# A change to a kernel

A Trainium2 kernel in raw Bass for eight cores. Each change is traced through the code before it is run; then its result is given, and at the end why.

## The inputs

From the reference program:

~~~python
D_MODEL = 1024
BATCH = 1
SEQ = 256
DEPTH = 4
DEC_BATCH = 1
DEC_SEQ = 512
PAST_LEN = 128
N_MIXERS = 3
N_A = (DEPTH + 2) // 3
N_B = (DEPTH + 1) // 3
N_C = DEPTH // 3
W_TOK = D_MODEL
N_MEM = 256
MEM_HEADS = 4
MEM_HEAD_DIM = 64
W_MEM = MEM_HEADS * MEM_HEAD_DIM
W_BRANCH = W_TOK + W_MEM
CONV_WIDTH = 31
RWKV_HEAD = 64
RWKV_HEADS = W_TOK // RWKV_HEAD
RANK_W = 64
RANK_A = 64
P_B = 3 * W_TOK + RANK_W + RANK_A
NA_HEAD_DIM = 64
NA_HEADS = W_TOK // NA_HEAD_DIM
GRID_W = 64
WIN_R = 8
WIN_C = 16
IN_A = 2 * W_TOK + W_MEM + W_BRANCH
IN_B = P_B + W_MEM + W_BRANCH
IN_C = 3 * W_TOK + W_MEM + W_BRANCH
RMS_EPS = 1e-6
LN_EPS = 1e-5
GN_EPS = 64e-5
DECAY_SCALE = math.exp(-0.5)
NEG_INF = -1e30
kernel_name = "hybrid_conv_rwkv7_natten_encoder"
_drawn_inputs = setup_inputs
def setup_inputs(seed: int = 0) -> dict:
    key = jax.random.key(seed)
    ks = jax.random.split(key, 32)
    f32 = jnp.float32
    def nrm(k, shape, scale):
        return jax.random.normal(k, shape, f32) * scale
    D = D_MODEL
    return {
        "x_prompt": nrm(ks[0], (BATCH, SEQ, D), 1.0),
        "x_sample": nrm(ks[1], (DEC_BATCH, DEC_SEQ, D), 1.0),
        "mem_prompt": nrm(ks[2], (BATCH, N_MEM, D), 1.0),
        "mem_sample": nrm(ks[3], (DEC_BATCH, N_MEM, D), 1.0),
        "pre_norm": 1.0 + nrm(ks[4], (DEPTH, D), 0.02),
        "post_norm": 1.0 + nrm(ks[5], (DEPTH, D), 0.02),
        "mem_norm": 1.0 + nrm(ks[6], (DEPTH, D), 0.02),
        "w_mem_kv": nrm(ks[7], (DEPTH, D, 2 * W_MEM), D ** -0.5),
        "a_w_in": nrm(ks[8], (N_A, D, IN_A), D ** -0.5),
        "a_conv_w": nrm(ks[9], (N_A, CONV_WIDTH, W_TOK), CONV_WIDTH ** -0.5),
        "a_conv_b": nrm(ks[10], (N_A, W_TOK), 0.02),
        "a_ln_g": 1.0 + nrm(ks[11], (N_A, W_TOK), 0.02),
        "a_ln_b": nrm(ks[12], (N_A, W_TOK), 0.02),
        "a_w_out": nrm(ks[13], (N_A, W_BRANCH, D), W_BRANCH ** -0.5),
        "b_w_in": nrm(ks[14], (N_B, D, IN_B), D ** -0.5),
        "b_mu": jax.random.uniform(ks[15], (N_B, 2, P_B), f32),
        "b_w0": nrm(ks[16], (N_B, 2, W_TOK), 0.5),
        "b_w_up": nrm(ks[17], (N_B, 2, RANK_W, W_TOK), 0.5 * RANK_W ** -0.5),
        "b_a0": nrm(ks[18], (N_B, 2, W_TOK), 0.3),
        "b_a_up": nrm(ks[19], (N_B, 2, RANK_A, W_TOK), 0.5 * RANK_A ** -0.5),
        "b_k_k": 0.85 + nrm(ks[20], (N_B, W_TOK), 0.05),
        "b_k_a": 1.0 + nrm(ks[21], (N_B, W_TOK), 0.05),
        "b_r_k": nrm(ks[22], (N_B, RWKV_HEADS, RWKV_HEAD), 0.1),
        "b_ln_g": 1.0 + nrm(ks[23], (N_B, W_TOK), 0.02),
        "b_ln_b": nrm(ks[24], (N_B, W_TOK), 0.02),
        "b_w_out": nrm(ks[25], (N_B, W_BRANCH, D), W_BRANCH ** -0.5),
        "c_w_in": nrm(ks[26], (N_C, D, IN_C), D ** -0.5),
        "c_rpb": nrm(ks[27], (N_C, NA_HEADS, 2 * WIN_R - 1, 2 * WIN_C - 1), 0.1),
        "c_w_out": nrm(ks[28], (N_C, W_BRANCH, D), W_BRANCH ** -0.5),
    }
def setup_inputs(seed=0):
    import zlib
    import numpy as np
    out = dict(_drawn_inputs(seed))
    spreads = {}
    factors = {'mem_norm': 8.0,
     'b_k_k': 21.907,
     'b_ln_g': 3.752,
     'b_ln_b': 7.703,
     'a_ln_g': 3.343,
     'a_ln_b': 4.075,
     'c_rpb': 8.0}
    for name, (base, spread) in spreads.items():
        noise = np.random.default_rng([zlib.crc32(name.encode()), seed]).standard_normal(out[name].shape)
        drawn = base * np.exp(spread * noise) if base else spread * noise
        out[name] = __import__('jax').numpy.asarray(drawn.astype(out[name].dtype))
    for name, factor in factors.items():
        out[name] = (out[name] * factor).astype(out[name].dtype)
    return out
~~~

## The kernel

This version passes the check below. Parts that the changes do not touch are left out, as marked.

~~~python
import math
from contextlib import ExitStack
import concourse.bass as bass
import numpy as np
from concourse import mybir
F32 = mybir.dt.float32
F32R = mybir.dt.float32r
ACT = mybir.ActivationFunctionType
ALU = mybir.AluOpType
AX_X = mybir.AxisListType.X
P = 128
D = 1024
KD = D // P
KB = (D + 256) // P
PART_LAYERS = (1, 2)
PART, REST = KD, KB - KD
N = 512
MEM = 256
TAPS = 31
HALO = TAPS // 2
CONV_TAPS = ((19, 12, 0), (15, 4, 12))
PE_TAPS = max(t[2] for t in CONV_TAPS)
# ... lines 23 to 27 left out
GROUP_CORES = (3, 5)
LOCAL_OUT = 104
L = LOCAL_OUT + 2 * HALO
WINDOWS = max(GROUP_CORES)
QT = L // 2
QT_ROWS = (slice(0, 64), slice(64, QT))
KINDS = (0, 1, 2, 0)
LAYERS = len(KINDS)
WIDTH = (N, N, L, L)
ROWS = (P, P, QT, QT)
MEM_UNITS = [2 * w // r for w, r in zip(WIDTH, ROWS)]
MEM_FIRST = [sum(MEM_UNITS[:l]) for l in range(LAYERS + 1)]
# ... lines 40 to 42 left out
C = 64
# ... lines 44 to 49 left out
APAR = TAPS + 3
NEG = -1e30
RING = 4
PLAIN_OUT = 1
# ... lines 54 to 61 stand in the diff
PERIODS = 8 * QUADS + 1
PREPS = 16
PE_PLAN = ({"F2": "p", "T0": "p", "B1": "Kpp", "B2": "Bpp", "B3": "upp", "B4": "pp", "B5": "pp"},
# ... lines 65 to 76 left out
FIRST_GAP = (10, 0, 0, 8)
GATE_GAPS = []
for l, u in enumerate(MEM_UNITS):
# ... lines 80 to 85 stand in the diff
PREPARED = 6
GN_DONE = 3
PAIR_TILES = {0: 2, 1: 3, 2: 3}
BETWEEN = [[("mem", 0)], [("q", 0)], [("mem", 1)], [("q", 1)], [("mem", 2)], [("q", 2)], [("mem", 3)], [("q", 3)]]
TAP_PARTS = (5, 4, 3)
MEAN_BEHIND = 3
# ... lines 92 to 96 left out
def weight_tiles():
# ... lines 98 to 102 left out
    for l, kind in enumerate(KINDS):
        q = [(l, "q", m, 0) for m in range(4)]
        gates = [(l, "gates", g, 0) for g in range(8)]
        behind, late = 8 - GATES_BEHIND[l], 8 - GATES_LATE[l]
# ... lines 107 to 124 left out
class Serial:
    def __init__(self, eng):
        self.eng, self.count = eng, {}
    def go(self, sem, ins):
        ins.then_inc(sem, 1)
        self.count[sem.name] = self.count.get(sem.name, 0) + 1
    def do(self, sem, ins):
        self.go(sem, ins)
        self.settle(sem)
    def settle(self, sem):
        self.eng.wait_ge(sem, self.count[sem.name])
def trunk_kernel(nc, x, mem, w_mem, w_a, w_b, w_c, w_out, gains, a_par, b_par, lora_up, bias,
# ... lines 137 to 141 left out
    with ctx:
        def sem(name):
            return ctx.enter_context(nc.semaphore(name))
        def sb(name, *shape, stack=ctx, dtype=F32):
            return stack.enter_context(nc.sbuf_tensor(name, [P, *shape], dtype))
        ps = ctx.enter_context(nc.psum_tensor("ps", [P, 8, 512], F32))
        xn = sb("xn", KD, N)
# ... lines 149 to 153 left out
        guard = sb("guard", 2)
        ident, ones, bones = square[:, 0, :], square[:, 1, :], square[:, 2, :]
        region = ExitStack()
        xT = sb("xT", KD, N, stack=region)
        sq = sb("sq", 2, N, stack=region)
        rstd = sb("rstd", N, stack=region)
        memr = sb("memr", KD, MEM, stack=region)
        memn = sb("memn", KD, MEM, stack=region)
        loc_x = sb("loc_x", KD, L, stack=region)
        loc_n = sb("loc_n", KD, L, stack=region)
# ... lines 164 to 166 left out
        z_out = sb("z_out", KD, N, stack=region)
# ... lines 168 to 171 left out
        mq = sb("mq", 2, N, stack=region)
# ... lines 173 to 180 left out
        z_pad = sb("z_pad", 2, N + 2 * HALO, stack=conv)
        z_tap = sb("z_tap", TAP_RING, N, stack=conv)
        z_pool = sb("z_pool", 2, N, stack=conv)
        diag = sb("diag", 2, PE_TAPS, P, stack=conv)
# ... lines 185 to 233 left out
        sq_ready, sq_used, guarded, log_taken, root, kept_rows, scaled, normed, picked = (sem(n) for n in
# ... lines 235 to 239 left out
        glu_done, conv_done, diag_done, conv_ps = (sem(n) for n in ("glu_done", "conv_done", "diag_done", "conv_ps"))
        conv_taps = [sem("conv_even"), sem("conv_odd")]
        tap_ready, tap_added, pool_sum = sem("tap_ready"), sem("tap_added"), sem("pool_sum")
        mean_done, centred, lsq_ready, lsq_used, l_log, l_root, l_scaled, l_silu, l_gated = (sem(n) for n in
# ... lines 244 to 254 left out
            ("c_r", "c_rt", "c_u", "c_ut", "c_s", "c_st", "c_y", "c_yt", "c_aged"))
        g_mean, g_centred, g_sq, g_var, eps_in, g_log, g_root, g_done = (sem(n) for n in
            ("g_mean", "g_centred", "g_sq", "g_var", "eps_in", "g_log", "g_root", "g_done"))
        hi_w, lo_w, hi_br, lo_br = (sem(n) for n in ("hi_w", "lo_w", "hi_br", "lo_br"))
        part_added, rest_done = sem("part_added"), sem("rest_done")
        block = ctx.enter_context(nc.Block())
        def conv_bank(i):
            return 3 if i % 2 == 0 else 7
        taps_before = [8 * sum(t[1] for t in CONV_TAPS[:la]) for la in range(2)]
        adds_before = [8 * sum(t[1] - 1 for t in CONV_TAPS[:la]) for la in range(2)]
        conv_ps_before = [8 * sum(t[2] > 0 for t in CONV_TAPS[:la]) for la in range(2)]
# ... lines 266 to 271 stand in the diff
        def out_norm(l):
            return 2 * l + 2
        def branch(k):
# ... lines 275 to 285 left out
        LEVEL_BANK, CHAIN_BANK, TURN_BANK, Y_AT = (2, 5), (3, 6), (4, 7), 3 * C
# ... lines 287 to 291 left out
        def _(sp):
            quarter = [slice(KD // QUARTERS * n, KD // QUARTERS * (n + 1)) for n in range(QUARTERS)]
            for n, blocks in enumerate(quarter):
                sp.dma_start(xT[:, blocks, :], x[:, blocks, :]).then_inc(x_in[n], 16)
# ... lines 296 to 301 left out
            def source(l, name, i, s):
                kind = KINDS[l]
                body, first = {0: (w_a, 28 * (l // 3)), 1: (w_b, 0), 2: (w_c, 0)}[kind]
# ... lines 305 to 308 left out
                src, at = {"mem": (w_mem, 4 * l + at), "out": (w_out, 8 * l + at), "part": (w_out, 8 * l + at)}.get(
                    name, (body, first + at))
                return src[at] if name == "out" else src[at][:, 0:KD * P]
            def before(l, name, i, s):
                kind = KINDS[l]
# ... lines 314 to 317 left out
                if name == "gates" and i == 0 and kind == 1:
                    sp.wait_ge(normed, 8 * in_norm(l) + 8)
                    sp.dma_start(spill, xT[:, :, :]).then_inc(x_spilled, 16)
# ... lines 321 to 323 left out
            def after(l, name, i, s):
                kind = KINDS[l]
                if (l, name, i, s) == (0, "pairs", 1, 1):
                    sp.dma_start(keep[:, :], valid).then_inc(keep_in, 16)
                if name == "pairs" and s == 2 and kind == 1:
                    if i:
                        sp.wait_ge(up_done, 4 * i)
                    else:
                        sp.wait_ge(gated[0], MEM_FIRST[l + 1])
                        sp.wait_ge(x_spilled, 48)
                        for dst, src in ((bpar[:, :], b_par), (reset[:, :], scan_c), (mask[:, :, :], scan_window),
                                         (level[:, :, :, :], level_c)):
                            sp.dma_start(dst, src).then_inc(bpar_in, 16)
                    sp.dma_start(up[:, :, :], lora_up[i]).then_inc(up_in, 16)
                if name == "pairs" and s == 2 and kind == 2:
                    if i:
                        sp.wait_ge(bm_ready, i)
                    for rows in QT_ROWS:
                        sp.dma_start(na_bias[rows, :, :, :].rearrange("p t h k -> p (t h k)"), bias[i][rows]).then_inc(bias_in, 16)
                if name == "pairs" and (i, s) == (0, 1) and kind == 2:
                    for rows in QT_ROWS:
                        sp.dma_start(na_mask[rows, :, :], na_window[rows]).then_inc(mask_in, 16)
                if name == "rest" and i == 1 and kind == 1:
                    sp.wait_ge(g_done, 8 * GN_DONE)
                    sp.dma_start(xT[:, :, :], spill).then_inc(x_back, 16)
                    sp.dma_start(memr[:, :, :], spill_mem).then_inc(mem_back, 16)
                    sp.dma_start(mk_mv[:, 0, :, :], spill_kv).then_inc(kv_back, 16)
                    sp.dma_start(keep[:, :], valid).then_inc(keep_in, 16)
                    sp.dma_start(keep_here[:, :], here).then_inc(keep_in, 16)
            for n, (l, name, i, s) in enumerate(order):
# ... lines 354 to 363 left out
                sp.dma_start(dst, src).then_inc(ring_in[slot], 16)
# ... lines 365 to 370 left out
        def _(pe):
# ... lines 372 to 390 left out
                def fill(n):
                    for _ in range(n):
                        next(steps, None)
                return fill
            def value_steps(l, i):
# ... lines 396 to 398 left out
                for c in range(4):
                    for k in range(KD):
                        ins = mm(ps[:, n % 2, c * P:(c + 1) * P], xn[:, k, c * P:(c + 1) * P], ring[:, n % RING, k * P:(k + 1) * P],
                                 start=k == 0, stop=k == KD - 1)
                        if k == KD - 1 and c == 3:
                            ins.then_inc(cols_done, 1)
# ... lines 405 to 409 left out
            def out_tile(l, i):
# ... lines 411 to 413 left out
                if n not in split_no:
                    pe.wait_ge(ring_in[n % RING], 16 * (n // RING + 1))
                    for k in range(KB):
                        if i == 0 and branch(k) < KD:
                            pe.wait_ge(l_gated, 8 * (l // 3) + branch(k) + 1)
                        ins = mm(dst, ring[:, n % RING, k * P:(k + 1) * P], br[:, branch(k), 0:w], start=k == 0, stop=k == KB - 1)
                    ins.then_inc(cols_done, 1)
# ... lines 421 to 423 left out
                for part, (a, b, ready) in enumerate(((w_hi, br_hi, hi_br), (w_hi, br_lo, lo_br), (w_lo, br_hi, None))):
                    if ready is None:
                        pe.wait_ge(lo_w, j + 1)
                    for k in range(KB):
                        if j == 0 and ready is not None:
                            pe.wait_ge(ready, k + 1)
                        ins = mm(dst, a[:, j % 2, k * P:(k + 1) * P], b[:, branch(k), 0:w],
                                 start=part == k == 0, stop=part == 2 and k == KB - 1)
                ins.then_inc(cols_done, 1)
            def part_steps(l, done):
                w = WIDTH[l]
                for i in range(8):
                    n = num[l, "part", i, 0]
                    for k in range(PART):
# ... lines 438 to 442 left out
                        ins = mm(ps[:, n % 2, 0:w], ring[:, n % RING, k * P:(k + 1) * P], br[:, branch(k), 0:w],
                                 start=k == 0, stop=k == PART - 1)
                        if k == PART - 1:
                            ins.then_inc(cols_done, 1)
                        yield
            def rest_tile(l, i):
# ... lines 449 to 454 left out
                for k in range(REST):
                    at = (t * REST + k) * P
                    ins = mm(ps[:, 2 + t, 0:w], ring[:, n % RING, at:at + P], br[:, branch(PART + k), 0:w],
                             start=k == 0, stop=k == REST - 1)
                ins.then_inc(rest_done if t < 3 else cols_done, 1)
            def sum_steps(q, w):
                if q:
                    pe.wait_ge(log_taken, q)
                for k in range(KD):
                    pe.wait_ge(sq_ready, 8 * q + k + 1)
                    mm(ps[:, 6, 0:w], ones, sq[:, k % 2, 0:w], start=k == 0, stop=k == KD - 1).then_inc(sq_used, 1)
# ... lines 466 to 469 left out
            def memory_steps(l):
                for i in range(2):
                    yield from project_steps(l, "mem", i, 0, memn, MEM, None if i else (mem_scaled, l))
                for i in range(2, 4):
# ... lines 474 to 476 left out
                    for c in range(2):
                        for k in range(KD):
                            ins = mm(ps[:, n % 2, c * P:(c + 1) * P], memn[:, k, c * P:(c + 1) * P],
                                     ring[:, n % RING, k * P:(k + 1) * P], start=k == 0, stop=k == KD - 1)
                            if k == KD - 1 and c == 1:
                                ins.then_inc(cols_done, 1)
                            if k % 2 == 1:
                                yield
# ... lines 485 to 491 stand in the diff
                    s_mm(u).then_inc(sc_done[a], 1)
                chunks = 4 if a else 2
                score(0)
# ... lines 495 to 500 stand in the diff
                        pe.wait_ge(gated[a], u * 2)
                    for h in range(2):
                        for c in range(chunks):
                            at = (h * chunks + c) * P
                            ins = nc.tensor.transpose(turned(h, c), exps[0:rows, u % 2, at:at + P], ident[0:rows, 0:rows])
                    ins.then_inc(tp_done[a], 1)
                    fill(gaps[2 * u + 1])
                    pe.wait_ge(pt_done[a], first + u + 1)
                    v_ready(u)
                    if u and not a:
                        pe.wait_ge(gated[a], first + u)
                    for h in range(2):
                        for c in range(chunks):
                            at = (h * chunks + c) * rows
                            ins = mm(ps[64 * h:64 * h + 64, 5, AV_AT:AV_AT + rows], v_of(u, h, c),
                                     probs_t[:, at:at + rows], start=c == 0, stop=c == chunks - 1)
                    ins.then_inc(av_done[a], 1)
            pe.wait_ge(const_in, 48)
            sum_squares(in_norm(0), N)
            sum_squares(mem_norm, MEM)
            for l in range(LAYERS):
                kind, w, rows = KINDS[l], WIDTH[l], ROWS[l]
                src = x_of(l)[1]
                if kind == 2:
# ... lines 525 to 531 stand in the diff
                if kind == 0:
                    la = l // 3
                    def taps(i):
                        pe_taps = CONV_TAPS[la][2]
                        if not pe_taps:
                            return
                        pe.wait_ge(glu_done, 9 * la + i + 2)
                        pe.wait_ge(diag_done, diag_before[la] + (i + 1) * pe_taps)
                        if i >= 2:
                            pe.wait_ge(conv_done, 8 * la + i - 1)
                        for n in range(pe_taps):
                            at = TAPS - pe_taps + n
                            ins = mm(ps[:, conv_bank(i), 0:w], diag[:, i % 2, n, :], z_pad[:, i % 2, at:at + w],
                                     start=n == 0, stop=n == pe_taps - 1)
                        ins.then_inc(conv_ps, 1)
# ... lines 547 to 553 stand in the diff
                                memory_tiles(KD)
                            else:
                                project(l, "q", m, 0, src, w)
                    for i in range(8):
                        for s in range(2):
                            project(l, "pairs", i, s, src, w, (normed, in_norm(l)) if i == s == l == 0 else None)
                        if i:
                            taps(i - 1)
                        if l == 0:
# ... lines 563 to 586 stand in the diff
                    pe.wait_ge(kv_back, 16)
                mk, mv = memory_of(l)
                tiles = w // rows
                def mem_scores(u):
# ... lines 591 to 597 stand in the diff
                    hp = u // tiles
# ... lines 599 to 605 stand in the diff
                        i, t = u // 2, u % 2
                        pe.wait_ge(cols_taken, num[l, "pairs", i, 0] + 1)
                        for h in range(2):
                            r = slice(64 * h, 64 * h + 64)
                            ins = mm(ps[0:QT, score_bank(u) + h, 0:N], na_q[r, i % 2, t * QT:(t + 1) * QT], na_k[r, i % 2, :],
                                     start=True, stop=True)
                        return ins
                    def na_steps():
                        for i in range(2, 8):
                            yield from project_steps(l, "pairs", i, 1, xn, N)
                            yield from value_steps(l, i)
                            yield from project_steps(l, "pairs", i, 0, loc_n, L)
                        yield from part_steps(l, lambda p: pe.wait_ge(gated[1], 4 * p + 4))
# ... lines 619 to 624 left out
                elif kind == 1:
# ... lines 626 to 631 left out
                    def lora_up(k):
# ... lines 633 to 635 left out
                        for b in range(2):
                            r = slice(64 * b, 64 * b + 64)
                            mm(outs_[b], up[r, d, :], tw[r, d, :], start=True, stop=True).then_inc(up_done, 1)
                    def key_norm(k):
                        pe.wait_ge(kk_sq, k + 1)
                        out = turn_bank(0, (kk_max, k + 1))
                        mm(out, bones, tmp[:, :], start=True, stop=True).then_inc(kk_ss, 1)
                    def bonus_sum(k):
                        pe.wait_ge(bon_in, k + 1)
                        out = turn_bank(1, (bon_done, k + 1))
                        mm(out, bones, bon[:, :], start=True, stop=True).then_inc(bon_ps, 1)
                    def group_mean(p):
                        pe.wait_ge(c_yt, 4 * p + 4)
                        out = turn_bank(1, (g_centred, p + 1))
                        mm(out, bones, ysum[:, p % 2, :], start=True, stop=True).then_inc(g_mean, 1)
                    def group_var(p):
                        pe.wait_ge(g_sq, p + 1)
                        out = turn_bank(1, (g_log, p + 1))
                        mm(out, bones, g_tmp[:, :], start=True, stop=True).then_inc(g_var, 1)
                    def period(g, gap):
# ... lines 656 to 660 left out
                        def heads(out, lhs, rhs_, **kw):
                            for b in range(2):
                                r = slice(64 * b, 64 * b + 64)
                                ins = mm(out[r], lhs[r], rhs_[r], **kw)
                            return ins
                        def each(d, at, lhs, rhs_, sem_):
                            for c in range(QUAD):
                                ins = heads(ps[:, LEVEL_BANK[d], at + c * C:at + (c + 1) * C], lhs[:, c, :], rhs_[:, c, :],
                                            start=True, stop=True)
                            ins.then_inc(sem_, 1)
                        def tokens(rows, d, c):
                            first = quad_at(d, qn) + c * C
                            return rows[:, p % 2, d, first:first + C]
                        def past(rows, d, c):
                            first = quad_at(d, qh) + c * C
                            return rows[:, ph % 3, d, first:first + C]
                        def pairs(out, d, rows):
                            for c in range(QUAD):
                                first = quad_at(d, qn) + c * C
                                ins = heads(out[:, c * P:(c + 1) * P].rearrange("p (x t) -> p x t", x=2),
                                            tokens(rows, d, c), ar[:, p % 3, d, :, first:first + C], start=True, stop=True)
                            ins.then_inc(q_pairs, 1)
# ... lines 683 to 871 left out
        def _(act):
# ... lines 873 to 905 left out
            def taker(takes):
                count, at = [0], [0]
                def after(n):
                    count[0] += n
                    while at[0] < len(takes) and takes[at[0]][0] <= count[0]:
                        takes[at[0]][1]()
                        at[0] += 1
                return after
            def attention_units(a, first, n, rows, src, turned, after, gaps):
                keys = 512 if a else 256
                def exp(u):
                    act.wait_ge(sc_max[a], first + u + 1)
                    for h in range(2):
                        a_.do(ex_done[a], f(exps[0:rows, u % 2, h * keys:(h + 1) * keys], src(u, h), ACT.Exp,
                                            bias=stat[0:rows, u % 2, h:h + 1], accum_out=stat[0:rows, u % 2, 2 + h:3 + h]))
                exp(0)
                for u in range(n):
                    if u + 1 < n:
                        if u >= 1:
                            act.wait_ge(tp_done[a], first + u)
                        exp(u + 1)
                    after(gaps[2 * u])
                    act.wait_ge(tp_done[a], first + u + 1)
                    if u >= 1:
                        act.wait_ge(av_done[a], first + u)
                    dst, from_ = turned
                    a_.do(pt_done[a], f(dst, from_, ACT.Copy))
                    after(gaps[2 * u + 1])
            act.wait_ge(guarded, 2)
            squares(in_norm(0), xT, N, lambda k: act.wait_ge(x_in[k * QUARTERS // KD], 16))
            mean_root(in_norm(0), N)
            squares(mem_norm, memr, MEM, lambda k: act.wait_ge(mem_in[k * QUARTERS // KD], 16))
            mean_root(mem_norm, MEM)
            for l in range(LAYERS):
                kind, w, rows = KINDS[l], WIDTH[l], ROWS[l]
# ... lines 941 to 958 left out
                if kind == 0:
                    la = l // 3
                    first_tap, count, pe_taps = CONV_TAPS[la]
                    act.wait_ge(apar_in, 16 * (la + 1))
                    def tap_products(i, which):
                        act.wait_ge(glu_done, 9 * la + i + 2)
                        for n in which:
                            at, c = taps_before[la] + i * count + n, first_tap + n
                            old = i * count + n - TAP_RING
                            if old >= 0:
                                act.wait_ge(tap_added, adds_before[la] + old // count * (count - 1) + max(old % count, 1))
                            a_.go(tap_ready, f(z_tap[:, at % TAP_RING, 0:w], z_pad[:, i % 2, c:c + w], ACT.Copy,
                                               scale=apar[:, i * APAR + c:i * APAR + c + 1]))
                    for i in range(8):
                        if i >= 2 and pe_taps:
                            act.wait_ge(conv_ps, conv_ps_before[la] + i - 1)
# ... lines 975 to 977 left out
                        act.wait_ge(glu_done, 9 * la + max(i, 1))
# ... lines 979 to 985 left out
                        else:
                            one, two, _ = TAP_PARTS
# ... lines 988 to 997 left out
                            if i:
                                tap_products(i - 1, range(one + two, count))
                def take_out(i):
                    return lambda: take(l, "part", i, 0, out_now[:, i, 0:w], ACT.Copy)
                def take_gate(i):
                    return lambda: take(l, "gates", i, 0, br[:, i, 0:w], ACT.Silu)
                fillers = [take_gate(i) for i in range(8 - GATES_BEHIND[l])]
# ... lines 1005 to 1034 stand in the diff
                        take_pair(p, 0)()
                    after = taker([(NA_STEPS * (p - 2) + KD * (n + 1), take_pair(p, s))
                                   for p in range(2, 8) for n, s in enumerate((1, 2, 0))] +
                                  [(6 * NA_STEPS + KD * (i + 1), take_out(i)) for i in range(8)])
                    attention_units(1, 0, 16, QT, lambda u, h: scores[0:QT, u % 2, h * N:(h + 1) * N],
                                    (probs_t[:, :].rearrange("p (h k) -> p h k", h=2), ps[:, 4:6, 0:4 * QT]), after, NA_GAPS)
                elif kind == 1:
# ... lines 1042 to 1092 left out
                    def period(g, gap):
# ... lines 1094 to 1099 left out
                        def turned(n, dst):
# ... lines 1101 to 1240 left out
        def _(pool):
# ... lines 1242 to 1251 left out
            for l in range(LAYERS):
# ... lines 1253 to 1270 left out
                elif KINDS[l] == 2:
                    pool.wait_ge(mask_in, 32)
                    pool.wait_ge(picked, 2 * (WINDOWS + 1))
# ... lines 1274 to 1280 left out
                elif KINDS[l] == 1:
                    pool.wait_ge(gated[0], MEM_FIRST[l + 1])
# ... lines 1283 to 1349 left out
        def _(dve):
            v_ = Serial(dve)
            ve = nc.vector
            stt = ve.scalar_tensor_tensor
            def norm(q, w, k_op, kept=None):
                dve.wait_ge(root, q + 1)
                if kept is not None:
                    v_.do(kept_rows, ve.tensor_tensor(rstd[:, 0:w], rstd[:, 0:w], kept, ALU.mult))
                for k in range(KD):
                    k_op(k)
                v_.settle(normed)
            def scale_by(row, src, dst, w):
                def k_op(k):
# ... lines 1363 to 1375 stand in the diff
                    v_.go(sc_max[a], ve.tensor_reduce(out=stat[0:rows, u % 2, 0:2], in_=src,
                                                      op=ALU.max, axis=AX_X, negate=True))
                def gate_(u):
                    dve.wait_ge(av_done[a], first + u + 1)
                    gate(u)
                top(0)
# ... lines 1382 to 1387 stand in the diff
                        heads(exps, u), heads(exps, u),
# ... lines 1389 to 1397 stand in the diff
                        a, b = max(at, 0), min(at + L, N)
                        part = dst[:, :, a - at:b - at]
                        v_.do(picked, stt(part, src[:, :, a:b], pick_c[:, c:c + 1], part, ALU.mult, ALU.add))
            v_.go(guarded, ve.memset(guard[:, 0:1], RMS_EPS))
            v_.go(guarded, ve.memset(guard[:, 1:2], LN_EPS))
            dve.wait_ge(const_in, 48)
            norm(in_norm(0), N, scale_by(0, xT, xn, N))
            norm(mem_norm, MEM, lambda k: v_.go(normed, ve.tensor_tensor(memr[:, k, :], memr[:, k, :], rstd[:, 0:MEM], ALU.mult)))
            for l in range(LAYERS):
                kind, w, rows = KINDS[l], WIDTH[l], ROWS[l]
                x_now, out_now = x_of(l)
                if kind == 0:
                    la = l // 3
                    dve.wait_ge(apar_in, 16 * (la + 1))
                    own, count, pe_taps = CONV_TAPS[la]
                    v_.do(glu_done, ve.memset(z_pad[:, :, :], 0.0))
                    def add_others(i):
                        dst = z_out[:, i, 0:w]
                        dve.wait_ge(tap_added, adds_before[la] + (i + 1) * (count - 1))
                        last = ve.tensor_tensor(dst, dst, z_pool[:, i % 2, 0:w], ALU.add)
                        if pe_taps:
                            v_.do(pool_sum, last)
                            dve.wait_ge(conv_ps, conv_ps_before[la] + i + 1)
                            last = ve.tensor_tensor(dst, dst, ps[:, conv_bank(i), 0:w], ALU.add)
                        v_.do(conv_done, last)
                    for i in range(8):
                        def tap(c):
                            return apar[:, i * APAR + c:i * APAR + c + 1]
                        def at(c):
                            return z_pad[:, i % 2, c:c + w]
                        dve.wait_ge(cols_taken, num[l, "pairs", i, 1] + 1)
                        if i >= 2:
                            dve.wait_ge(tap_ready, taps_before[la] + (i - 1) * count)
                            if pe_taps:
                                dve.wait_ge(conv_ps, conv_ps_before[la] + i - 1)
                        v_.do(glu_done, ve.tensor_tensor(at(HALO), z_in[:, i % 2, 0:w], z_gate[:, i % 2, 0:w], ALU.mult))
                        dst, even, odd = z_out[:, i, 0:w], ps[:, TAP_BANK, 0:w], ps[:, TAP_BANK + 1, 0:w]
                        last_even = (own - 1) // 2 * 2
                        v_.go(conv_taps[0], ve.tensor_scalar(even, at(0), tap(0), tap(TAPS), ALU.mult, ALU.add))
                        v_.go(conv_taps[1], ve.tensor_scalar(odd, at(1), tap(1), None, ALU.mult))
                        for c in range(2, own):
# ... lines 1439 to 1441 left out
                            v_.go(conv_taps[c % 2], stt(new, at(c), tap(c), old, ALU.mult, ALU.add))
                        v_.settle(conv_taps[0])
                        v_.settle(conv_taps[1])
# ... lines 1445 to 1465 stand in the diff
                        dve.wait_ge(hi_br, k + 1)
                        b = branch(k)
                        v_.go(lo_br, ve.tensor_tensor(br_lo[:, b, :], br[:, b, :], br_hi[:, b, :], ALU.subtract))
                    for k in range(KD):
                        dve.wait_ge(l_silu, 8 * la + k + 1)
                        dst = br[:, k, 0:w]
                        v_.go(l_gated, ve.tensor_tensor(dst, dst, z_out[:, k, 0:w], ALU.mult))
# ... lines 1473 to 1475 left out
                elif kind == 2:
                    def na_bias_of(u):
                        i, t = u // 2, u % 2
                        dve.wait_ge(bm_ready, i + 1)
                        return na_bm[0:QT, i % 2, t, :, :]
                    def na_gate(u):
                        i, t = u // 2, u % 2
                        for h in range(2):
                            r = slice(64 * h, 64 * h + 64)
# ... lines 1485 to 1491 stand in the diff
                        one_minus_ka[:, :].unsqueeze(2), bpar[:, 0:8 * BPAR].rearrange("p (k c) -> p k c", c=BPAR)[:, :, KA:KA + 1],
                        -1.0, 1.0, ALU.mult, ALU.add))
                    for d in range(2):
                        dve.wait_ge(lora_shift, d + 1)
                        v_.do(lora_mix, stt(tw[:, d, :], tw[:, d, :], bpar[:, 8 * BPAR + d:8 * BPAR + d + 1],
                                            lora[:, 1:1 + N], ALU.mult, ALU.add))
# ... lines 1498 to 1537 left out
                    def keys(k):
# ... lines 1539 to 1748 left out
    at = np.arange(L) + c * LOCAL_OUT - HALO
# ... lines 1750 to 1755 left out
    bias = rpb.reshape(8, 2, 15, 31)[:, :, dr, dc].reshape(8, 2, 2, QT, N).transpose(0, 3, 2, 1, 4)
# ... lines 1757 to 1771 left out
        rows = np.concatenate([a["a_conv_w"][j], a["a_conv_b"][j:j + 1], a["a_ln_g"][j:j + 1], a["a_ln_b"][j:j + 1]], 0)
# ... lines 1773 to 1775 left out
    rows = [mu[d, n * D:(n + 1) * D] for d in range(2) for n in range(3)]
    rows += [a["b_w0"][0, 0], a["b_w0"][0, 1], a["b_a0"][0, 0], a["b_a0"][0, 1], a["b_k_k"][0], a["b_k_a"][0],
             a["b_r_k"][0].reshape(-1), a["b_ln_g"][0], a["b_ln_b"][0]]
    rows = np.stack(rows).reshape(BPAR, KD, P).transpose(2, 1, 0).reshape(P, -1)
# ... lines 1780 to 1812 left out
~~~

## The check

Each version is built for the chip and then run in the instruction-level simulator with its race detector on. The run must end, and the outputs must be finite and agree with the reference within bounds. A version can fail by a data race, a semaphore race, a deadlock, NaN or inf, wrong values, a read of memory that it has not written, or a refusal by the build. The simulator fills memory that was never written with NaN and refuses most reads of bytes that still belong to an earlier tile. The race detector takes semaphore waits and drains, with what follows from them, as order. Queue order serves between TensorE's matmuls and transposes, except in the row-tile case below; on another engine it does not order a compute instruction's write after an earlier compute instruction's read, whatever the distance. It also counts as data races, when nothing orders them, two engines on one PSUM bank and 32-partition quadrant, reads included; two matmuls from different row tiles of one tiling mode into one bank and quadrant; and two Pool instructions in which different Q7 cores both read or both write the same 16 partitions, the cores being counted from each operand's start partition. A wait on an engine's compute instruction covers its earlier compute instructions. Most reads of SBUF or PSUM bytes last written under another tensor's name are refused, padding included.

## Change 1, to the kernel above

~~~diff
--- before.py
+++ after.py
@@ -54,8 +54,8 @@
 AV_AT = 384
 def share(total, parts):
     return [total * (n + 1) // parts - total * n // parts for n in range(parts)]
-GATES_AHEAD = (3, 0, 2, 4)
-GATES_WITHIN = (1, 0, 0, 2)
+GATES_AHEAD = (3, 0, 2, 0)
+GATES_WITHIN = (1, 0, 0, 0)
 GATES_BEHIND = (0, 4, 0, 0)
 GATES_LATE = (0, 3, 0, 0)
 BEHIND_STEPS = share((GATES_BEHIND[1] - GATES_LATE[1] + 3) * KD, 8)
@@ -80,6 +80,7 @@
     steps = (8 - GATES_AHEAD[l] - GATES_WITHIN[l] - GATES_BEHIND[l] + 4 * (l == 0)) * KD - FIRST_GAP[l]
     first, *others = share(steps, 2 * u)
     GATE_GAPS.append([first + FIRST_GAP[l]] + others)
+GATE_GAPS[3] = [2 * KD, 2 * KD, 2 * KD, KD, KD, KD, KD, 0]
 NA_STEPS = 3 * KD
 NA_GAPS = [5] * 12 + [6] * 12 + [10] * 4 + [9] * 4
 LAST_STEPS = (8, 14)
@@ -266,6 +267,14 @@
         diag_before = [8 * sum(t[2] for t in CONV_TAPS[:la]) for la in range(2)]
         def score_bank(u):
             return 2 if u % 2 == 0 else 6
+        def mem_scores_at(l, u):
+            if l == 3:
+                return ps[0:ROWS[l], 2:7:4, u % 2 * MEM:(u % 2 + 1) * MEM]
+            return ps[0:ROWS[l], score_bank(u):score_bank(u) + 2, 0:MEM]
+        def mean_bank(l):
+            return 3 if l == 3 else 2
+        def spread_bank(l):
+            return 7 if l == 3 else 4
         mem_norm = 1
         def in_norm(l):
             return 2 * l + 1 if l else 0
@@ -485,7 +494,7 @@
             def memory(l):
                 for _ in memory_steps(l):
                     pass
-            def attention_units(a, first, n, rows, s_mm, turned, v_ready, v_of, fill, gaps):
+            def attention_units(a, first, n, rows, s_mm, turned, v_ready, v_of, fill, gaps, scored=lambda: None):
                 def score(u):
                     if u >= 2:
                         pe.wait_ge(ex_done[a], (first + u - 1) * 2)
@@ -495,6 +504,8 @@
                 for u in range(n):
                     if u + 1 < n:
                         score(u + 1)
+                    if u == 0:
+                        scored()
                     fill(gaps[2 * u])
                     pe.wait_ge(p_done[a], first + u + 1)
                     if a and u:
@@ -525,7 +536,7 @@
                     for p in range(2):
                         project(l, "pairs", p, 1, xn, N, None if p else (normed, in_norm(l)))
                         values(l, p)
-                    pe.wait_ge(picked, 2 * (WINDOWS + 1))
+                    pe.wait_ge(picked, WINDOWS + 1)
                 if l:
                     for i in range(4):
                         project(l, "q", i, 0, src, w, None if i or kind == 2 else (normed, in_norm(l)))
@@ -547,7 +558,7 @@
                     memory_tiles = filler(memory_steps(0))
                     def mean_of(k):
                         pe.wait_ge(conv_done, 8 * la + k + 1)
-                        return mm(ps[:, 2, 0:w], ones, z_out[:, k, 0:w], start=k == 0, stop=k == KD - 1)
+                        return mm(ps[:, mean_bank(l), 0:w], ones, z_out[:, k, 0:w], start=k == 0, stop=k == KD - 1)
                     def between(i):
                         for name, m in BETWEEN[i]:
                             if name == "mem":
@@ -563,24 +574,42 @@
                             between(i)
                             if i >= MEAN_BEHIND:
                                 mean_of(i - MEAN_BEHIND)
-                    taps(7)
+                    if l == 0:
+                        taps(7)
+                def spread_steps():
+                    for k in range(KD):
+                        pe.wait_ge(lsq_ready, 8 * la + k + 1)
+                        mm(ps[:, spread_bank(l), 0:w], ones, sq[:, k % 2, 0:w], start=k == 0, stop=k == KD - 1).then_inc(lsq_used, 1)
+                        yield
+                def mean_steps():
+                    for k in range(KD):
+                        ins = mean_of(k)
+                        if k == KD - 1:
+                            ins.then_inc(mean_done, 1)
+                        yield
                 def gate_steps(which):
                     for i in which:
                         yield from project_steps(l, "gates", i, 0, src, w)
                 def attention_filler():
+                    if l == 3:
+                        yield from gate_steps(range(2))
+                        yield from mean_steps()
+                        yield from gate_steps(range(2, 3))
+                        yield from spread_steps()
+                        yield from gate_steps(range(3, 8))
+                        return
                     yield from gate_steps(range(8 - GATES_BEHIND[l]))
                     if l == 0:
                         yield from memory_steps(1)
                 fill = filler(attention_filler())
                 fill(GATES_AHEAD[l] * KD)
-                if kind == 0:
-                    for k in range(0 if l else 8 - MEAN_BEHIND, KD):
+                if l == 0:
+                    for k in range(8 - MEAN_BEHIND, KD):
                         ins = mean_of(k)
                     ins.then_inc(mean_done, 1)
                     fill(GATES_WITHIN[l] * KD)
-                    for k in range(KD):
-                        pe.wait_ge(lsq_ready, 8 * la + k + 1)
-                        mm(ps[:, 4, 0:w], ones, sq[:, k % 2, 0:w], start=k == 0, stop=k == KD - 1).then_inc(lsq_used, 1)
+                    for _ in spread_steps():
+                        pass
                 pe.wait_ge(cols_taken, num[l, "q", 3, 0] + 1)
                 pe.wait_ge(cols_taken, num[l, "mem", 3, 0] + 1)
                 if l == 2:
@@ -591,7 +620,7 @@
                     hp, t = u // tiles, u % tiles
                     for h in range(2):
                         r = slice(64 * h, 64 * h + 64)
-                        ins = mm(ps[0:rows, score_bank(u) + h, 0:MEM], mq[r, hp, t * rows:(t + 1) * rows], mk[r, hp, :],
+                        ins = mm(mem_scores_at(l, u)[:, h, :], mq[r, hp, t * rows:(t + 1) * rows], mk[r, hp, :],
                                  start=True, stop=True)
                     return ins
                 def mem_v(u, h, c):
@@ -599,7 +628,7 @@
                     return mv[:, c, (2 * hp + h) * 64:(2 * hp + h + 1) * 64]
                 attention_units(0, MEM_FIRST[l], MEM_UNITS[l], rows, mem_scores,
                                 lambda h, c: ps[:, 4, (2 * h + c) * rows:(2 * h + c + 1) * rows],
-                                lambda u: None, mem_v, fill, GATE_GAPS[l])
+                                lambda u: None, mem_v, fill, GATE_GAPS[l], (lambda: taps(7)) if l == 3 else lambda: None)
                 pe.wait_ge(gated[0], MEM_FIRST[l + 1])
                 if kind == 2:
                     def na_scores(u):
@@ -1005,30 +1034,36 @@
                 if l == 0:
                     fillers += [take_memory(1, i) for i in range(4)]
                 after = taker([(KD * (i + 1), t) for i, t in enumerate(fillers)])
-                if l == 0:
-                    tap_products(7, range(count))
-                elif kind == 0:
-                    after(2 * KD)
-                    tap_products(7, range(count))
-                    after(-2 * KD)
-                after(GATES_AHEAD[l] * KD)
-                if kind == 0:
+                def spread_squares():
                     for k in range(KD):
                         act.wait_ge(centred, 8 * la + k + 1)
                         if k >= 2:
                             act.wait_ge(lsq_used, 8 * la + k - 1)
                         a_.do(lsq_ready, f(sq[:, k % 2, 0:w], z_out[:, k, 0:w], ACT.Square))
-                    after(GATES_WITHIN[l] * KD)
+                def spread_root():
                     act.wait_ge(lsq_used, 8 * (la + 1))
-                    a_.do(l_log, f(rstd[:, 0:w], ps[:, 4, 0:w], ACT.Ln, scale=1.0 / D, bias=guard[:, 1:2]))
+                    a_.do(l_log, f(rstd[:, 0:w], ps[:, spread_bank(l), 0:w], ACT.Ln, scale=1.0 / D, bias=guard[:, 1:2]))
                     a_.do(l_root, f(rstd[:, 0:w], rstd[:, 0:w], ACT.Exp, scale=-0.5))
+                def swish():
                     for k in range(KD):
                         act.wait_ge(l_scaled, 8 * la + k + 1)
                         b = k * APAR + TAPS
                         a_.do(l_silu, f(z_out[:, k, 0:w], z_out[:, k, 0:w], ACT.Silu, scale=apar[:, b + 1:b + 2],
                                         bias=apar[:, b + 2:b + 3]))
+                if kind == 0:
+                    tap_products(7, range(count))
+                if l == 3:
+                    g0, g1, g2, g3, g4, g5, g6, g7 = fillers
+                    after = taker([(KD, g0), (2 * KD, g1), (4 * KD, g2), (4 * KD, spread_squares), (5 * KD, spread_root), (6 * KD, g3),
+                                   (7 * KD, g4), (8 * KD, g5), (9 * KD, g6), (9 * KD, swish), (10 * KD, g7)])
+                after(GATES_AHEAD[l] * KD)
+                if l == 0:
+                    spread_squares()
+                    after(GATES_WITHIN[l] * KD)
+                    spread_root()
+                    swish()
                 attention_units(0, MEM_FIRST[l], MEM_UNITS[l], rows,
-                                lambda u, h: ps[0:rows, score_bank(u) + h, 0:MEM],
+                                lambda u, h: mem_scores_at(l, u)[:, h, :],
                                 (probs_t[:, 0:4 * rows], ps[:, 4, 0:4 * rows]), after, GATE_GAPS[l])
                 if kind == 2:
                     for p in range(2):
@@ -1363,13 +1398,13 @@
                     v_.go(normed, stt(dst[:, k, 0:w], src[:, k, 0:w], gain[:, row * KD + k:row * KD + k + 1],
                                       rstd[:, 0:w], ALU.mult, ALU.mult))
                 return k_op
-            def attention_units(a, first, n, rows, bias_of, gate):
+            def attention_units(a, first, n, rows, scores_of, bias_of, gate, ahead_of=lambda u: None, behind=lambda u: None):
                 keys = 512 if a else 256
                 def heads(buf, u):
                     return buf[0:rows, u % 2, 0:2 * keys].rearrange("p (h k) -> p h k", h=2)
                 def top(u):
                     dve.wait_ge(sc_done[a], first + u + 1)
-                    src = ps[0:rows, score_bank(u):score_bank(u) + 2, 0:keys]
+                    src = scores_of(u)
                     if bias_of:
                         v_.do(sc_biased[a], ve.tensor_tensor(heads(scores, u), src, bias_of(u), ALU.add))
                         src = heads(scores, u)
@@ -1382,6 +1417,7 @@
                 for u in range(n):
                     if u + 1 < n:
                         top(u + 1)
+                    ahead_of(u)
                     dve.wait_ge(ex_done[a], (first + u + 1) * 2)
                     v_.do(p_inv[a], ve.reciprocal(stat[0:rows, u % 2, 4:6], stat[0:rows, u % 2, 2:4]))
                     v_.go(p_done[a], ve.tensor_tensor(
@@ -1389,9 +1425,10 @@
                         stat[0:rows, u % 2, 4:6].unsqueeze(2).to_broadcast([rows, 2, keys]), ALU.mult))
                     if u:
                         gate_(u - 1)
+                    behind(u)
                 gate_(n - 1)
             def pick_window():
-                for src, dst in ((xT, loc_x), (xn, loc_n)):
+                for src, dst in ((xn, loc_n), (xT, loc_x)):
                     v_.do(picked, ve.memset(dst[:, :, :], 0.0))
                     for c in range(WINDOWS):
                         at = c * LOCAL_OUT - HALO
@@ -1445,21 +1482,31 @@
                         v_.do(conv_taps[0], ve.tensor_tensor(dst, dst, odd, ALU.add))
                         if i:
                             add_others(i - 1)
-                    add_others(7)
-                    dve.wait_ge(mean_done, la + 1)
-                    for k in range(KD):
-                        v = z_out[:, k, 0:w]
-                        v_.do(centred, stt(v, ps[:, 2, 0:w], -1.0 / D, v, ALU.mult, ALU.add))
-                    dve.wait_ge(l_root, la + 1)
-                    for k in range(KD):
-                        v_.go(l_scaled, ve.tensor_tensor(z_out[:, k, 0:w], z_out[:, k, 0:w], rstd[:, 0:w], ALU.mult))
+                    def centre_all():
+                        dve.wait_ge(mean_done, la + 1)
+                        for k in range(KD):
+                            v = z_out[:, k, 0:w]
+                            v_.do(centred, stt(v, ps[:, mean_bank(l), 0:w], -1.0 / D, v, ALU.mult, ALU.add))
+                    def scale_all():
+                        dve.wait_ge(l_root, la + 1)
+                        for k in range(KD):
+                            v_.go(l_scaled, ve.tensor_tensor(z_out[:, k, 0:w], z_out[:, k, 0:w], rstd[:, 0:w], ALU.mult))
+                    if l == 0:
+                        add_others(7)
+                        centre_all()
+                        scale_all()
                 dve.wait_ge(cols_taken, num[l, "q", 3, 0] + 1)
                 tiles = w // rows
                 def mem_gate(u):
                     hp, t = u // tiles, u % tiles
                     dst = br[:, KD + hp, t * rows:(t + 1) * rows]
                     v_.go(gated[0], ve.tensor_tensor(dst, dst, ps[:, 5, AV_AT:AV_AT + rows], ALU.mult))
-                attention_units(0, MEM_FIRST[l], MEM_UNITS[l], rows, None, mem_gate)
+                if l == 3:
+                    attention_units(0, MEM_FIRST[l], MEM_UNITS[l], rows, lambda u: mem_scores_at(l, u), None, mem_gate,
+                                    lambda u: add_others(7) if u == 0 else None,
+                                    lambda u: centre_all() if u == 0 else scale_all() if u == 1 else None)
+                else:
+                    attention_units(0, MEM_FIRST[l], MEM_UNITS[l], rows, lambda u: mem_scores_at(l, u), None, mem_gate)
                 if kind == 0:
                     dve.wait_ge(cols_taken, num[l, "gates", 7, 0] + 1)
                     def low(k):
@@ -1485,7 +1532,7 @@
                             dst = br[r, i, t * QT:(t + 1) * QT]
                             v_.go(gated[1], ve.tensor_tensor(dst, dst, ps[r, 5, AV_AT:AV_AT + QT], ALU.mult))
                     dve.wait_ge(cols_taken, num[l, "gates", 7, 0] + 1)
-                    attention_units(1, 0, 16, QT, na_bias_of, na_gate)
+                    attention_units(1, 0, 16, QT, lambda u: ps[0:QT, score_bank(u):score_bank(u) + 2, 0:N], na_bias_of, na_gate)
                 elif kind == 1:
                     dve.wait_ge(bpar_in, 64)
                     v_.do(lora_mix, ve.tensor_scalar(
~~~

### Trace

1. Hunks in diff order.
   - Constants: `GATES_AHEAD[3]` and `GATES_WITHIN[3]` become 0, and `GATE_GAPS[3]` becomes [16,16,16,8,8,8,8,0].
   - Helpers: `mem_scores_at`, `mean_bank` (3 for layer 3) and `spread_bank` (7 for layer 3).
   - PE attention: `scored()` runs after `score(1)`.
   - PE layer 2: the `picked` wait drops from 12 to 6.
   - PE conv tail: mean, spread and `taps(7)` move into the layer 3 memory attention.
   - PE scores and ACT exp go through `mem_scores_at`.
   - ACT: squares, root and swish become taker entries for layer 3.
   - DVE attention: new `scores_of`, `ahead_of` and `behind`; `pick_window` swaps its order.
   - DVE layer 3: `add_others(7)`, `centre_all` and `scale_all` run inside the attention.
   - DVE neighbourhood attention: `scores_of` is the former slice.

2. Step counts for layer 3. The filler yields 16 (gates 0, 1), 8 (mean), 8 (gate 2), 8 (spread), then 40 (gates 3 to 7), 80 in all. The gaps sum to 16·3 + 8·4 = 80. MEM_UNITS[3] = 2·134/67 = 4, so 8 gaps are right. ACT's thresholds 8, 16, 32, 32, 40, 48, 56, 64, 72, 72, 80 follow the same sequence.

3. `picked` in layer 2. `pick_window` now does `(xn, loc_n)` first: one memset and five window adds, each through `v_.do`, so `picked` = 6 means `loc_n` is whole. PE's printed reads in `project(l, "q", ..., src, w)` and `project_steps(..., loc_n, L)` take the normalized window. Pool still waits for 12. No printed PE operand is `loc_x`. This one closes on the 6.

4. Can layer 3 hang? PE issues `score(0)`, `score(1)`, then `taps(7)`.
   - `taps(7)` waits `glu_done` 9+9 = 18 and `conv_done` 14. DVE supplies both inside its conv loop, before any attention.
   - ACT does `tap_products(7)`, then exp(0), which waits for the first `sc_max`.
   - DVE does top(0), top(1), `add_others(7)` (needing `conv_ps` 8 of that layer), then waits for exp(0).
   - None of these waits points back.

5. The rest of unit 0 and unit 1.
   - PE fills gates 0 and 1, waits `p_done`, transposes, then fills mean and gate 2.
   - The mean waits `conv_done` 9..16, all met because DVE did `add_others(7)` before `p_done`.
   - DVE's `centre_all` waits `mean_done` 2, which PE gives in this fill.
   - ACT at count 32 takes gate 2, then runs `spread_squares`. From k = 2 it needs `lsq_used` 9, and PE's spread starts in the fill of unit 1, after av(0).
   - av(0) needs only ACT's `pt_done`, sent before the squares. ACT then reaches the root at 40, DVE scales behind unit 1, and swish at 72 finds `l_scaled` coming.
   - No cycle appears.

6. Banks 3 and 7 in layer 3. Conv even tiles use 3 and odd tiles use 7. DVE reads the last, bank 7, in `add_others(7)`. Mean in bank 3 and spread in bank 7 start after `p_done`, which follows that read. Spread's first matmul also waits `lsq_ready`, which follows `centred`. ACT reads bank 7 after `lsq_used` 16 and DVE reads bank 3 after `mean_done`. Both are guarded.

7. Row tiles in the scores. `mem_scores_at(3, u)` is `ps[0:67, 2:7:4, u % 2 * MEM:...]`, banks 2 and 6. Head 0 contracts rows 0:64 into bank 2, head 1 contracts rows 64:128 into bank 6. Each row tile keeps its own bank, so no matmul pair from different row tiles meets in one bank. The DVE source has one PSUM input with shape 67×2×256, matching the heads, which is legal.

8. The other dimension: units 0 and 1 now differ only in columns 0:256 against 256:512, within the same banks 2 and 6. Formerly unit 0 had banks 2, 3 and unit 1 had banks 6, 7. Is a unit's write ordered with the reads of its neighbour? PE's code is:
   - `score(0)`; then at u = 0 `score(u + 1)`.
   - `if u >= 2: pe.wait_ge(ex_done[a], (first + u - 1) * 2)`, so `score(1)` waits for nothing.
   
   DVE's `top(0)` waits `sc_done[0]` ≥ first+1 and then `tensor_reduce` reads banks 2 and 6, partitions 0:67. `score(0)` gives that value before `score(1)` is complete. So PE writes banks 2 and 6, quadrants 0 to 2, with DVE's read unordered against it. The columns are disjoint, but the Trainium skill's PSUM page says a different address in the same bank and quadrant still collides.

9. Does an indirect wait close it? `top(0)` would have to wait first+2, or `score(1)` would have to wait on `sc_max` or `ex_done`. The header arithmetic leaves no unseen line between `if u >= 2`, its wait, `s_mm(u)` and the loop, and the same holds around `top(0)`. DVE's preceding wait, `cols_taken` for q 3, concerns an earlier tile. Nothing closes it.

10. A second pair: ACT exp(0) against DVE top(1). exp(0) waits `sc_max` first+1 and reads banks 2 and 6. DVE proceeds at u = 0 straight to `top(1)`, waiting only `sc_done` first+2, and reads banks 2 and 6 at columns 256:512. Neither waits for the other, and ACT against DVE reads count as well.

11. A later trip. `score(2)` waits `ex_done` (first+1)·2, so unit 0's exp is over. exp(1) may still be reading the same two banks while `score(2)` writes them. Likewise, `score(3)` waits for exp(1) only, while top(2) and exp(2) read those banks. The overlap recurs on each unit.

12. Layers 0 to 2 take the else branch of `mem_scores_at`, with the two bank pairs apart as before, so the first trouble is in layer 3.

13. Weighing: steps 2 to 7 close. Steps 8, 10 and 11 leave bank-sharing accesses with no semaphore between them, independent of timing. The detector should stop at `score(1)` against `top(0)` or its ACT/DVE neighbour. Wrong values would come only behind that, and no hang precedes it. The forecast is a PSUM bank conflict in layer 3's memory attention.

Verdict before the run: it fails with a data race (chance of passing: 3 in 100).

### Result

The version failed with a data race.

~~~text
PsumBankConflict: PSUM bank conflict (core 0): DVE READ(ps) and the earlier PE WRITE(ps) both use PSUM bank 2, partitions 0-31, and nothing orders them: the earlier instruction is PE instruction #8355 and engine DVE is only synchronized with PE instructions through #8354.
Prior Instruction I-10780 :  PE Matmult out=[dt.float32@ps_set+1280:[[4096, 67], [1, 256]]] in=[dt.float32@mk_mv_set+1024:[[2048, 64], [1, 256]], dt.float32@mq_set+67:[[1024, 64], [1, 67]]] start_tensor_calc=True stop_tensor_calc=True tile_size=(64, 128) tile_position=(0, 0) 
Current Instruction I-18910 : DVE TensorReduce out=[dt.float32@stat_set:[[16, 67], [1, 2]]] in=[dt.float32@ps_set+1024:[[4096, 67], [2048, 2], [1, 256]]] op=AluOpType.max axis=AxisListType.X negate=True  update:S[sc_max0]++1
  Fi
~~~

## Trying a fix

Step 8 found this fault: PE #8355 is `score(1)`'s head 0, writing bank 2 at `ps_set+1280`; DVE's `top(0)` reads from `ps_set+1024` and is synchronized only through #8354. Each unit needs its own bank, with the heads, being different row tiles, ordered by a semaphore inside it.

~~~diff
--- before.py
+++ after.py
@@ -259,4 +259,5 @@
         hi_w, lo_w, hi_br, lo_br = (sem(n) for n in ("hi_w", "lo_w", "hi_br", "lo_br"))
         part_added, rest_done = sem("part_added"), sem("rest_done")
+        head_done = sem("head_done")
         block = ctx.enter_context(nc.Block())
         def conv_bank(i):
@@ -270,5 +271,5 @@
         def mem_scores_at(l, u):
             if l == 3:
-                return ps[0:ROWS[l], 2:7:4, u % 2 * MEM:(u % 2 + 1) * MEM]
+                return ps[0:ROWS[l], score_bank(u), 0:2 * MEM].rearrange("p (h k) -> p h k", h=2)
             return ps[0:ROWS[l], score_bank(u):score_bank(u) + 2, 0:MEM]
         def mean_bank(l):
@@ -623,4 +624,7 @@
                         ins = mm(mem_scores_at(l, u)[:, h, :], mq[r, hp, t * rows:(t + 1) * rows], mk[r, hp, :],
                                  start=True, stop=True)
+                        if l == 3 and h == 0:
+                            ins.then_inc(head_done, 1)
+                            pe.wait_ge(head_done, u + 1)
                     return ins
                 def mem_v(u, h, c):
~~~

Units 0 and 2 now use bank 2, units 1 and 3 bank 6; two heads of 256 columns fill one bank exactly. `score(u)` waits for the exponentials of unit u - 2, hence for its maximum too, and `head_done` orders the two row tiles with counts 1 to 4. Banks 3 and 7 stay free for mean and spread. One semaphore is added. The main risk is a left-out buffer or bank use that the earlier scores now meet. Chance of passing: 77 in 100.

The patched version passed the check.

The run confirms that giving each unit its own bank and ordering its two heads with `head_done` passes the check; the patched version was not run on a chip. It cures the fault, and bank placement and wait were not tested apart. Given up is the overlap of a unit's two score matmuls in layer 3. Mean and spread stay in banks 3 and 7 inside the attention. Moving mean and spread elsewhere would not by itself leave each head its own bank under the former placement, since `taps(7)` still writes bank 7 after `score(1)`. The patch note's "Each unit needs its own bank" is stricter than the rule: by the printed waits, keeping banks 2 and 6 for both units and letting `score(1)` wait for the exponentials of unit 0 would order the accesses too. That was not run.

## Why change 1 failed

The rule comes from the check and the Trainium skill's PSUM page: two engines must not be unordered on one bank and 32-partition quadrant, even at different columns.

Before the change, unit 0 used banks 2 and 3 and unit 1 banks 6 and 7. `score(1)` needed no wait against `top(0)`, and from unit 2 on the wait for `ex_done` covered the reuse of a pair.

A chip is harmed too: the skill page gives `PSUM_COLLISION`, wrong reads and status 1004 when the accesses overlap.

The trace in hindsight. Step 8 decided it, and steps 9 and 10 hold with it.

The recounts hold: 80 filler steps against 80 in the gaps, `picked` 6, `glu_done` 18, `conv_done` 14, `lsq_used` 9.

The further pair in step 10 follows from the code, but the failing run stopped before it could report it. The patched version lacks it, since neighbouring units use different banks.

Step 11 is false, and so is the part of step 13 that rests on it. ACT finishes `exp(u)` before it gives `pt_done` for unit u - 1, and PE waits for that `pt_done` before it issues `score(u + 1)`. So `score(2)` comes after `exp(1)`, and `score(3)` after `top(2)` and `exp(2)`. `top(u + 1)` waits for `score(u + 1)`, so from u = 1 on it comes after `exp(u)` as well. The missing order is only at the start, where `score(1)` and `top(1)` have no such wait behind them. Step 5's finding of no cycle was not tested by the failing run; the patched version ran to its end with the same filler order. Step 7 held only while each head had its own bank; with both heads in one bank, the row tiles need the wait that the patch adds.

To carry over. When a change packs alternating PSUM buffers into different columns of the same banks, check each engine's write and read of neighbouring units by bank and quadrant, because the waits that sufficed for separate banks may no longer order them. Follow the waits of the whole loop too: here they order the later units, and only the first two are left open.
